# Two-layer transformer trunk with split-precision matmuls and gated feed-forward

A Trainium2 kernel in Tile, and a series of changes to it. Each change is traced through the code, then its result is given.

Weight blocks stream over `nc.sync` into `wf` tiles. Unless a piece is native, `split` turns it into a rounded half `wh` and a remainder `wl`, and the tensor engine multiplies both with split activations, such as those in `xhl`, accumulating in three `mm` banks or in named banks. `run` walks the list of pieces, and every `hook()` emits at most one split fragment, advances all side generators by one step and flushes at most one pending evacuation. Evacuations are held back until `norm_gen` sets `norm["ready"]`; most start with `fsum`, where the scalar engine copies half of a bank into a `tb` tile and, one step later, the vector engine adds the other half into a `ta` tile. Tile dependencies order the engines, and slots are reused when the last reader is done.

## The inputs

The reference program's inputs, by name, type and shape:

~~~text
x: float32 [1, 256, 2048]
rel_bias: float32 [32, 8]
norm_mix: float32 [2, 2048]
norm_ffn: float32 [2, 2048]
norm_final: float32 [2048]
ev_w_in: float32 [1, 2048, 4616]
ev_b_forget: float32 [1, 8]
ev_sinks: float32 [1, 8]
ev_w_out: float32 [1, 2048, 2048]
od_w_in: float32 [1, 2048, 6696]
od_cmp_pos: float32 [1, 2, 32, 128]
od_cmp_w1: float32 [1, 2, 4096, 256]
od_cmp_w2: float32 [1, 2, 256, 128]
od_conv_w: float32 [1, 4, 3072]
od_a_log: float32 [1, 8]
od_dt_bias: float32 [1, 8]
od_gdn_norm: float32 [1, 128]
od_w_out: float32 [1, 2048, 2048]
ffn_w_up: float32 [2, 2048, 11264]
ffn_conv_w: float32 [2, 3, 5632]
ffn_conv_b: float32 [2, 5632]
ffn_w_down: float32 [2, 5632, 2048]
~~~

## The kernel

This version passes the check below. Parts that the changes do not touch are left out, as marked.

~~~python
from contextlib import ExitStack
import numpy as np
import concourse.bass as bass
import concourse.tile as tile
from concourse import mybir
from concourse._compat import with_exitstack
F32 = mybir.dt.float32
F32R = mybir.dt.float32r
I32 = mybir.dt.int32
AF = mybir.ActivationFunctionType
ALU = mybir.AluOpType
PSUM = bass.MemoryType.PSUM
DRAM = bass.MemoryType.DRAM
T = 256
DM = 2048
KT = 16
DFF = 5632
HT = DFF // 128
HH = HT // 2
SCALE = 128 ** -0.5
EPS = 1e-6
NEG = -1e30
DEPTH = 2
NW = 3
PF = (1,)
WI = 2
YR = 4
S1 = 2
S2 = 4
FO = 4
WF = 1
# ... lines 32 to 35 left out
WC = 1
WN = 2
WQ = 3
FR = 4
FF = 2
W0 = 5
WP = 2
WE = 4
WT = 4
WS = 3
WARM = 9
def _t5_bucket(dist):
    n = np.maximum(dist, 0)
    lr = np.log(np.maximum(n, 1).astype(np.float32) / np.float32(16)) / np.float32(np.log(128 / 16))
    large = np.minimum(16 + (lr * np.float32(16)).astype(np.int32), 31)
    return np.where(n < 16, n, large)
def _pack(parts):
    off, cols, o = {}, [], 0
    for name, a in parts:
        b = np.zeros((128, a.shape[1]), np.float32)
        b[:a.shape[0]] = a
        cols.append(b)
        off[name] = (o, a.shape[1])
        o += a.shape[1]
    return np.ascontiguousarray(np.concatenate(cols, 1)), off
def _consts():
# ... lines 62 to 77 left out
    pj = p % 64
    blk = (p[:, None] // 64) == (p[None, :] // 64)
    lv, lvt = [], []
    for s in (1, 2, 4, 8, 16, 32):
# ... lines 82 to 97 left out
    c3, o3 = _pack([
        ("btri", (blk & (p[:, None] <= p[None, :])).astype(f)),
        ("half", np.stack([p < 64, p >= 64], 1).astype(f)),
        ("swap", ((p[:, None] + 64) % 128 == p[None, :]).astype(f)),
# ... lines 102 to 105 left out
_VEC = {}
# ... lines 107 to 111 left out
def trunk(ctx, tc, a, out):
    nc = tc.nc
    V, A, G, P = nc.vector, nc.scalar, nc.gpsimd, nc.tensor
    ctx.enter_context(tc.manual_schedule())
    keep = ctx.enter_context(tc.tile_pool(name="keep", bufs=1))
    tmp = ctx.enter_context(tc.tile_pool(name="tmp", bufs=2))
    psm = ctx.enter_context(tc.tile_pool(name="psm", bufs=3, space=PSUM))
    pss = ctx.enter_context(tc.tile_pool(name="pss", bufs=1, space=PSUM))
    dram = ctx.enter_context(tc.tile_pool(name="dram", bufs=1, space=DRAM))
    def big(tag, shape, dt=F32, name=None):
        return keep.tile(shape, dt, tag=tag, name=name or tag)
    def bank(tag):
        return pss.tile([128, 512], F32, tag=tag, name=tag)
    loads, pieces, sides = [], [], []
    state = {"fr": FR, "nl": 0, "ns": 0, "i": 0}
    wf_tiles, sp_tiles = {}, {}
    def issue_load(l):
        src, n = loads[l]
        if callable(src):
            wf_tiles[l] = src()
            return
        t = tmp.tile([128, 2048], F32, tag="wf", name="wf", bufs=3)
        nc.sync.dma_start(t[:, :n], src)
        wf_tiles[l] = t
    def split(i):
        pc = pieces[i]
        t = wf_tiles[pc["load"]]
        if "parts" in pc:
            wh = tmp.tile([128, 1024], F32R, tag="wh", name="wh", bufs=NW)
            wl = tmp.tile([128, 1024], F32R, tag="wl", name="wl", bufs=NW)
            for k in pc["rows"]:
                frags.append(lambda k=k: split_x(k, 0))
            for o, c, n, e in pc["parts"]:
                def piece(o=o, c=c, n=n, e=e):
                    A.copy(wh[:, c:c + n], t[:, o:o + n])
                    e.tensor_tensor(wl[:, c:c + n], t[:, o:o + n], wh[:, c:c + n].bitcast(F32), op=ALU.subtract)
                frags.append(piece)
            sp_tiles[i] = (wh, wl)
            return
        w = t[:, pc["off"]:pc["off"] + pc["n"]]
        if pc["native"]:
            sp_tiles[i] = (w, None)
            return
        wh = tmp.tile([128, 1024], F32R, tag="wh", name="wh", bufs=NW)
        wl = tmp.tile([128, 1024], F32R, tag="wl", name="wl", bufs=NW)
        n = pc["n"]
        fr = pc["fr"]
        m = n // fr
        def part(c, e):
            A.copy(wh[:, c], w[:, c])
            e.tensor_tensor(wl[:, c], w[:, c], wh[:, c].bitcast(F32), op=ALU.subtract)
        for q in range(fr):
            frags.append(lambda c=slice(q * m, q * m + m if q < fr - 1 else n),
                         e=G if i > 12 and fr == 4 and q in PF else V: part(c, e))
        sp_tiles[i] = (wh, wl)
    frags = []
    def settle():
        while frags:
            frags.pop(0)()
    def step_sides():
        for s in list(sides):
            s[1] -= 1
            if s[1] > 0 or (s[2] is not None and not s[2]()):
                continue
            advance(s)
    def advance(s):
        try:
            r = next(s[0])
        except StopIteration:
            sides.remove(s)
            s[3] = True
            return
        s[2] = r if callable(r) else None
        s[1] = 0 if callable(r) else r
    def side(gen, now=False):
        s = [gen, 0, None, False]
        if now:
            sides.insert(0, s)
            advance(s)
        else:
            sides.append(s)
        return s
    ready = {}
    def start(fn, ps, key):
        g = fn(ps)
        if g is not None:
            s = side(g, True)
            if key is not None:
                ready[key] = s
    def need(key):
        s = ready.pop(key, None)
        if s is not None:
            drain(s)
    def drain(s):
        while not s[3]:
            if s[2] is not None:
                assert s[2]()
            advance(s)
    pending = []
    norm = {"ready": True}
    def flush():
        if pending and norm["ready"]:
            pending.pop(0)()
    def room(n):
        while len(pending) > n:
            flush()
            step_sides()
    def run():
        while state["i"] < len(pieces):
            i = state["i"]
            while state["ns"] < len(pieces) and state["ns"] < i + NW:
                l = pieces[state["ns"]]["load"]
                while state["nl"] < len(loads) and state["nl"] <= l + 2:
                    issue_load(state["nl"])
                    state["nl"] += 1
                split(state["ns"])
                state["ns"] += 1
            pc = pieces[i]
            if pc["pre"]:
                pc["pre"]()
            wh, wl = sp_tiles.pop(i)
            pc["mm"](wh, wl)
            settle()
            for fn in pc["after"] if isinstance(pc["after"], list) else [pc["after"]]:
                if fn:
                    pending.append(fn)
                    flush()
            state["i"] += 1
    def add_piece(load, off, n, mm, after=None, pre=None, native=False):
        pieces.append(dict(load=load, off=off, n=n, mm=mm, after=after, pre=pre, native=native, fr=state["fr"]))
    def hook():
        if frags:
            frags.pop(0)()
        step_sides()
        flush()
    def f_job(src, nk, rhs, evac, pre=None, key=None, tag=None, one=False):
        box = {}
        k0 = 0
        first = True
        while k0 < nk:
            lk = min(16, nk - k0)
            loads.append((src[:, k0:k0 + lk, :].rearrange("p k c -> p (k c)"), lk * 128))
            l = len(loads) - 1
            o = 0
            while o < lk:
                n = min(8, lk - o)
                kk = k0 + o
                def mm(wh, wl, kk=kk, n=n):
                    if kk == 0:
                        if not tag:
                            room(2)
                        box["ps"] = bank(tag) if tag else psm.tile([128, 512], F32, tag="mm", name="mm")
                    ps = box["ps"]
                    for q in range(n):
                        k = kk + q
                        xb = rhs(k)
                        c = slice(q * 128, (q + 1) * 128)
                        if one:
                            P.matmul(ps[:, 0:256], wh[:, c], xb[:, 0, :], start=k == 0, stop=False)
                            P.matmul(ps[:, 0:256], wh[:, c], xb[:, 1, :], start=False, stop=False)
                            P.matmul(ps[:, 0:256], wl[:, c], xb[:, 0, :], start=False, stop=k == nk - 1)
                        else:
                            P.matmul(ps, wh[:, c], xb.rearrange("p a t -> p (a t)"), start=k == 0, stop=False)
                            P.matmul(ps[:, 256:512], wl[:, c], xb[:, 0, :], start=False, stop=k == nk - 1)
                        if q % 2 or q == n - 1:
                            hook()
                last = k0 + o + n == nk
                add_piece(l, o * 128, n * 128, mm, (lambda: start(evac, box["ps"], key)) if last else None,
                          pre if first else None)
                first = False
                o += n
            k0 += lk
    def v_job(src, ncol, xs, evac, pre=None):
        box = {}
        per = 1024 // ncol
        k0 = 0
        while k0 < KT:
            lk = min(2 * per, KT - k0)
            loads.append((src[:, k0:k0 + lk, :].rearrange("p k c -> p (k c)"), lk * ncol))
            l = len(loads) - 1
            o = 0
            while o < lk:
                n = min(per, lk - o)
                kk = k0 + o
                def mm(wh, wl, kk=kk, n=n):
                    if kk == 0:
                        room(1)
                        box["ps"] = [psm.tile([128, 512], F32, tag="mm", name="mm") for _ in range(2)]
                    for q in range(n):
                        k = kk + q
                        c = slice(q * ncol, (q + 1) * ncol)
                        for b in range(2):
                            ps = box["ps"][b][:, :ncol]
                            xh = xs(k)[:, 0, b * 128:(b + 1) * 128]
                            xl = xs(k)[:, 1, b * 128:(b + 1) * 128]
                            P.matmul(ps, xh, wh[:, c], start=k == 0, stop=False)
                            P.matmul(ps, xl, wh[:, c], start=False, stop=False)
                            P.matmul(ps, xh, wl[:, c], start=False, stop=k == KT - 1)
                    hook()
                last = kk + n == KT
                add_piece(l, o * ncol, n * ncol, mm, (lambda: evac(box["ps"])) if last else None,
                          pre if kk == 0 else None)
                o += n
            k0 += lk
    def boot_job(src, evacs, rhs, bring):
        box = {}
        nb = len(evacs)
        for c in range(4):
            loads.append((lambda c=c: bring(c), nb * 512))
            for q in range(2):
                def mm(wh, wl, c=c, q=q):
                    if c == q == 0:
                        box["ps"] = [psm.tile([128, 512], F32, tag="mm", name="mm") for _ in range(nb)]
                    for j in range(nb):
                        ps = box["ps"][j]
                        for r in range(2):
                            k = 4 * c + 2 * q + r
                            w = slice((2 * j + r) * 128, (2 * j + r + 1) * 128)
                            xb = rhs(k)
                            P.matmul(ps, wh[:, w], xb.rearrange("p a t -> p (a t)"), start=k == 0, stop=False)
                            P.matmul(ps[:, 256:512], wl[:, w], xb[:, 0, :], start=False, stop=k == KT - 1)
                        hook()
                last = c == 3 and q == 1
                add_piece(len(loads) - 1, 0, nb * 256, mm,
                          [lambda j=j: start(evacs[j], box["ps"][j], None) for j in range(nb)] if last else None)
                pieces[-1]["rows"] = range(4 * c + 2 * q, 4 * c + 2 * q + 2)
                pieces[-1]["parts"] = [(j * 512 + q * 256, j * 256, 256, G if j == 1 else V) for j in range(nb)]
    def load_c(src, pack, tag, parts=128):
        t = big(tag, [128, pack.shape[1]], name=tag)
        nc.sync.dma_start(t, src)
        return t
    ident = c0 = big("c0", [128, 128])
    vec = big("vec", [128, _o])
    ones = big("ones", [128, 128])
    hT = big("hT", [128, KT, T])
    G.memset(ones, 1.0)
    nv = _VEC["g"][1]
    nc.scalar.dma_start(vec[:, :nv], a["vec"][:, :nv])
    A.activation(tmp.tile([128, 2], F32, tag="nv", name="warm")[:, :1], ones[:, :1], AF.Square)
    row = big("row", [128, 32])
    nc.scalar.dma_start(row, bass.AP(tensor=a["row"].tensor, offset=a["row"].offset, ap=[[0, 128], [1, 32]]))
    def vc(name, i, w=1):
        o = _VEC[name][0] + i
        return vec[:, o:o + w]
    def cs(t, pack, name, i=0, w=None, rows=128):
        o, n = pack[1][name]
        return t[:rows, o + i:o + i + (w or n)]
    xhl = big("xhl", [128, KT, 2, T], F32R)
    acc = {}
    def split_x(k, gi):
        g = vc("g", gi * 16 + k)
        A.activation(xhl[:, k, 0], hT[:, k], AF.Copy, scale=g)
        V.scalar_tensor_tensor(xhl[:, k, 1], hT[:, k], g, xhl[:, k, 0].bitcast(F32), op0=ALU.mult, op1=ALU.subtract)
    def squares(k):
        h = hT[:, k]
        if k == 0:
            acc["t"] = tmp.tile([128, T], F32, tag="acc", name="acc", bufs=1)
            A.activation(acc["t"], h, AF.Square)
        else:
            q = tmp.tile([128, T], F32, tag="sq", name="sq", bufs=1)
            A.activation(q, h, AF.Square)
            gadd(acc["t"], acc["t"], q)
        acc["n"] = k + 1
    def gmul(out, x, y):
        G.tensor_tensor(out, x, y, op=ALU.mult)
    def gadd(out, x, y):
        G.tensor_tensor(out, x, y, op=ALU.add)
    def rsqrt(y, v, n, it=3):
        t = tmp.tile([128, 16], F32, tag="rs", name="rs", bufs=2)[:, :n]
        V.tensor_scalar(t.bitcast(I32), v.bitcast(I32), 1, None, op0=ALU.logical_shift_right)
        V.tensor_scalar(y.bitcast(I32), t.bitcast(I32), -1.0, float(0x5f3759df), op0=ALU.mult, op1=ALU.add)
        for _ in range(it):
            yield
            V.scalar_tensor_tensor(t, y, -0.5, y, op0=ALU.mult, op1=ALU.mult)
            V.tensor_tensor(t, t, v, op=ALU.mult)
            V.scalar_tensor_tensor(y, t, 1.5, y, op0=ALU.add, op1=ALU.mult)
    def rsqrt_now(*x):
        for _ in rsqrt(*x):
            pass
    R = {}
    def norm_gen(scaled=False, w=4):
        yield lambda: acc.get("n") == KT
        yield w
        acc["n"] = 0
        ps = bank("s4")
        for b in range(2):
            P.matmul(ps[:, b:b + 1], acc["t"][:, b * 128:(b + 1) * 128], ones[:, 0:1], start=True, stop=True)
        v = tmp.tile([128, 2], F32, tag="nv", name="nv")
        col = tmp.tile([128, 2], F32, tag="rcol", name="rcol")
        V.tensor_scalar(v, ps[:, 0:2], 1.0 / DM, EPS, op0=ALU.mult, op1=ALU.add)
        rsqrt_now(col, v, 2)
        yield 2 * w
        ps = bank("s4")
        for b in range(2):
            P.transpose(ps[:, b * 128:(b + 1) * 128], col[:, b:b + 1].to_broadcast([128, 128]), ident)
        bc = tmp.tile([128, T], F32, tag="rbc", name="rbc", bufs=1)
        A.copy(bc, ps[:, :T])
        R["col"], R["bc"] = col, bc
        if scaled:
            bs = tmp.tile([128, T], F32, tag="rbs", name="rbs", bufs=1)
            A.activation(bs, ps[:, :T], AF.Copy, scale=SCALE)
            R["bs"] = bs
        norm["ready"] = True
    def fsum(ps):
        tb = tmp.tile([128, T], F32, tag="tb", name="tb", bufs=2)
        A.copy(tb, ps[:, T:2 * T])
        yield WF
        t = tmp.tile([128, T], F32, tag="ta", name="ta", bufs=2)
        V.tensor_tensor(t, ps[:, :T], tb, op=ALU.add)
        return t
    def to_res(k, gi, scaled):
        def ev(ps):
            t = yield from fsum(ps)
            e = V if k > 12 else G
            if scaled:
                e.tensor_tensor(t, t, R["bc"], op=ALU.mult)
            e.tensor_tensor(hT[:, k], hT[:, k], t, op=ALU.add)
            if gi == "none":
                return
            y = YR if k < 12 else 2
            yield 4 if scaled else y
            if gi is not None:
                split_x(k, gi)
                yield y
            squares(k)
        return ev
    fin = {}
    def to_out(k):
        g = vc("g", 64 + k)
        def ev(ps):
# ... lines 442 to 444 left out
            if k == KT - 1:
# ... lines 446 to 448 left out
                t = tmp.tile([128, T], F32, tag="ta", name="ta", bufs=2)
                V.tensor_tensor(t, ps[:, :T], R["bc"], op=ALU.mult)
                V.tensor_tensor(t, t, hT[:, k], op=ALU.add)
                q = tmp.tile([128, T], F32, tag="sq", name="sq", bufs=1)
# ... lines 453 to 460 left out
            squares(k)
            A.activation(o, hT[:, k], AF.Copy, scale=g)
        return ev
    def xk(k):
        need(("x", k))
        return xhl[:, k]
    def hsplit(dst_h, dst_l, ps, eng=None):
        A.copy(dst_h, ps)
        (eng or V).tensor_tensor(dst_l, ps, dst_h.bitcast(F32), op=ALU.subtract)
    def softplus(x, n, name):
        t = [tmp.tile([128, n], F32, tag=f"sp{q}", name=f"sp{q}", bufs=1) for q in range(5)]
# ... lines 472 to 484 left out
        res = tmp.tile([128, n], F32, tag=name, name=name, bufs=1)
# ... lines 486 to 489 left out
    rb = tmp.tile([32, 8], F32, tag="rb", name="rb", bufs=1)
    nc.scalar.dma_start(rb, a["rel_bias"])
    scr = [dram.tile([8, 384], F32, name=f"scr{q}") for q in range(2)]
    def bias_gen():
        yield 34
        ps = bank("s0")
        P.matmul(ps[:8, :384], rb, cs(cb, _CB, "onehot", rows=32), start=True, stop=True)
        brow = []
        for q, m in enumerate(("mask_a", "mask_c")):
            brow.append(tmp.tile([8, 384], F32, tag=f"E{q}", name="brow", bufs=1))
            V.tensor_tensor(brow[q], ps[:8, :384], cs(cb, _CB, m, rows=8), op=ALU.add)
        for q in range(2):
            yield 4
            nc.scalar.dma_start(scr[q], brow[q])
        yield 16
        state["bias"] = True
    def load_bias(q, h, tag):
        t = tmp.tile([128, T], F32, tag=tag, name="bias", bufs=1)
        r = scr[q]
        nc.scalar.dma_start(t, bass.AP(tensor=r.tensor, offset=r.offset + h * 384 + 1, ap=[[1, 128], [1, T]]))
        return t
    def last_keys(t, n):
        return bass.AP(tensor=t.tensor, offset=t.offset + n - 1, ap=[t.ap[0], [-1, n]])
    def small(tag, n, bufs=1):
        return tmp.tile([128, n], F32, tag=tag, name=tag, bufs=bufs)
    def head_gen(h, tags, u, q, k, v, add1, add0, oT, extra=None, sink=None):
        S = bank(tags[0])
        last = extra is None
        P.matmul(S[:, 0:T], q[:, 128:256], k, start=True, stop=last)
        if extra:
            el, er = extra
            P.matmul(S[:, 0:T], el[:, 128:256], er, start=False, stop=True)
        P.matmul(S[:, T:384], q[:, 0:128], k[:, 0:128], start=True, stop=last)
        if extra:
            P.matmul(S[:, T:384], el[:, 0:128], er[:, 0:128], start=False, stop=True)
        yield 2
        E = tmp.tile([128, 512], F32, tag=f"E{u}", name="E", bufs=1)
# ... lines 527 to 550 left out
        PT = tmp.tile([128, 512], F32, tag=f"PT{u}", name="PT", bufs=1)
# ... lines 552 to 558 left out
    def even_mixer():
# ... lines 560 to 577 left out
        lsd = tmp.tile([128, 2, 40], F32, tag="lsd", name="lsd", bufs=1)
        G.memset(lsd, 0.0)
        crow = tmp.tile([40, T], F32, tag="cT0", name="crow", bufs=1)
        def c_gen():
# ... lines 582 to 593 left out
            done["c"] = True
        def ev_q(h):
            def ev(ps):
                t = yield from fsum(ps)
                gmul(qa[:, h], t, R["bs"])
                done["qa"] += 1
            return ev
        def ev_k(g):
            def ev(ps):
                t = yield from fsum(ps)
                gmul(ka[:, g], t, R["bc"])
            return ev
        def ev_vaf(ps):
            for b in range(2):
                A.activation(va[:, b], ps[b][:, :256], AF.Copy, scale=R["col"][:, b:b + 1])
                V.scalar_tensor_tensor(fx[:, b * 8:b * 8 + 8], ps[b][:, 256:264], R["col"][:, b:b + 1], bf,
                                       op0=ALU.mult, op1=ALU.add)
            done["va"] = 1
            side(c_gen())
        def ev_vb(n):
            def ev(ps):
                for b in range(2):
                    A.activation(vb[:, b, n * 512:(n + 1) * 512], ps[b], AF.Copy, scale=R["col"][:, b:b + 1])
                done["vb"] += 1
            return ev
        qk = {}
        def ev_qkb(h, j):
            def ev(ps):
                t = yield from fsum(ps)
                if j == 0:
                    qk[h] = tmp.tile([128, 2, T], F32, tag=f"n{h % 4}", name="qkb", bufs=1)
                gmul(qk[h][:, j], t, R["bs"] if j == 0 else R["bc"])
                done["qb"] += j
            return ev
        def a_gen():
            for h in range(8):
                yield lambda: done["qa"] > h and done["va"] and state.get("bias")
                if h == 0:
                    nxt = load_bias(0, 0, "bias0")
# ... lines 633 to 640 left out
        def ep(h):
            G.tensor_copy(el[h % 2][0:8], ident[0:8, h:h + 1].to_broadcast([8, T]))
            V.tensor_scalar(el[h % 2][32:40], crow[32:40], ident[32:40, 32 + h:33 + h], None, op0=ALU.mult)
        def b_gen():
            nonlocal oB
            for h in range(8):
                yield lambda: done["qb"] > h and done["c"]
                if h == 0:
                    oB = big("t16_1", [128, 8, 2, T], F32R, name="oB")
# ... lines 650 to 656 left out
                                    causal, causal[:, 128:], oB[:, h], extra=(e, er))
        x = xk
        wF, wV0, wV1 = a["w_evF"], a["w_evV0"], a["w_evV1"]
        blk = iter(range(3, 26))
        boot_job(wF[0:3], [ev_k(0), ev_k(1), ev_q(0)], lambda k: xhl[:, k], lambda c: bring(c, wF))
        for h in range(1, 8):
            f_job(wF[next(blk)], 16, x, ev_q(h), tag={1: "s2", 2: "s3"}.get(h))
            if h == 2:
                v_job(wV0, 264, x, ev_vaf)
        ag = side(a_gen())
        for n in range(2):
            v_job(wV1[n], 512, x, ev_vb(n))
        for h in range(8):
            for j in range(2):
                f_job(wF[next(blk)], 16, x, ev_qkb(h, j))
        bg = side(b_gen())
        wo = a["w_evO"]
        for n in range(16):
            f_job(wo[n, :, 0:8], 8, lambda k: oA[:, k], to_res(n, "none", False),
                  pre=(lambda: drain(ag)) if n == 0 else None)
        state["fr"] = FO
        for n in range(16):
            f_job(wo[n, :, 8:16], 8, lambda k: oB[:, k], to_res(n, 2, False), key=("x", n),
                  pre=(lambda: drain(bg)) if n == 0 else None)
    def ffn(l, gi_next):
        wu, wd = a[f"w_up{l}"], a[f"w_dn{l}"]
        state["fr"] = FF
        def hid(half):
            ts = [big("t8_0", [128, 4, 2, T], F32R, name="hid0"), big("t8_1", [128, 4, 2, T], F32R, name="hid1"),
                  big("t8_2", [128, 4, 2, T], F32R, name="hid2"), big("t16_0", [128, 8, 2, T], F32R, name="hid3"),
                  big("t4", [128, 2, 2, T], F32R, name="hid4")]
            return [t[:, q] for t in ts for q in range(t.shape[1])]
        for half in range(2):
            box = {}
            for jj in range(HH):
                j = half * HH + jj
                def ev_u(ps, jj=jj, half=half, box=box):
                    if jj == 0:
                        box["h"] = hid(half)
                    tb = tmp.tile([128, T], F32, tag="tb", name="tb", bufs=2)
                    A.copy(tb, ps[:, T:2 * T])
                    u = tmp.tile([128, T], F32, tag=f"n{jj % 2}", name="u", bufs=1)
                    V.tensor_tensor(u, ps[:, :T], tb, op=ALU.add)
                    box["u"] = u
                def ev_g(ps, jj=jj, j=j, box=box, half=half):
                    u = box["u"]
                    t = yield from fsum(ps)
                    gp = tmp.tile([128, T + 4], F32, tag=f"E{j % 2}", name="gp", bufs=1)
                    G.memset(gp[:, 0:2], 0.0)
                    gmul(gp[:, 2:T + 2], t, R["bc"])
                    yield 4
                    cw = lambda i: vc("fcw", (l * 3 + i) * HT + j)
                    c = tmp.tile([128, T], F32, tag=f"PT{j % 2}", name="cv", bufs=1)
                    A.activation(c, gp[:, 2:T + 2], AF.Identity, scale=cw(2), bias=vc("fcb", l * HT + j))
                    V.scalar_tensor_tensor(c, gp[:, 1:T + 1], cw(1), c, op0=ALU.mult, op1=ALU.add)
                    V.scalar_tensor_tensor(c, gp[:, 0:T], cw(0), c, op0=ALU.mult, op1=ALU.add)
                    yield 2
                    A.activation(c, c, AF.Silu)
                    gmul(u, u, c)
                    yield 2
                    d = box["h"][jj]
                    hsplit(d[:, 0], d[:, 1], u)
                f_job(wu[2 * j], 16, xk, ev_u)
                f_job(wu[2 * j + 1], 16, xk, ev_g, key=("hid", half, jj))
            def hk(k, half=half, box=box):
                need(("hid", half, k))
                return box["h"][k]
            for n in range(16):
                if half and gi_next is None:
                    f_job(wd[half, n], HH, hk, to_out(n), one=n == KT - 1)
                else:
                    f_job(wd[half, n], HH, hk,
                          to_res(n, gi_next if half else "none", True), key=("x", n) if half else None)
    def start_norm(scaled=False, w=4):
        def f():
            norm["ready"] = False
            side(norm_gen(scaled, w))
        return f
    def last_after(fn):
        pc = pieces[-1]
        prev = pc["after"]
        def f():
            prev()
            fn()
        pc["after"] = f
    def odd_mixer():
        state["fr"] = FR
        c2 = c3 = qc = ksw = vsw = oC = gba = gsb = kc = vcc = sc = w2 = hid = ngh = gd_v = None
        done = {"qc": 0, "cmp": False, "tok": False, "nsa": 0, "xpe": 0}
        inv_done, scan_done, v_done, carry, cnt, oD, xpe = {}, {}, {}, {}, {}, {}, {}
        v4 = lambda t: t.rearrange("p (a b) -> p a b", a=4)
        def setup():
# ... lines 749 to 757 left out
            hid = big("chid", [128, 2, 2, 32])
            kvs = big("t8_2", [128, 2048], name="kvs")
            ksw = kvs[:, 0:1024].rearrange("p (g s t) -> p g s t", g=2, s=2)
            vsw = kvs[:, 1024:2048].rearrange("p (b s c) -> p b s c", b=2, s=2)
# ... lines 762 to 783 left out
        def tok_gen():
# ... lines 785 to 796 left out
            bg = tmp.tile([128, 2, 2, 8], F32, tag="bg", name="bg", bufs=1)
# ... lines 798 to 803 left out
            bx = tmp.tile([128, 2, 2, 8], F32, tag="bx", name="bx", bufs=1)
            V.tensor_copy(bx.rearrange("p b s h -> p (b s h)"), ps[:, :32])
            gp = tmp.tile([128, 4, 4], F32, tag="gpl", name="gpl", bufs=1)
# ... lines 807 to 828 left out
        def ev_v0(ps):
            for b in range(2):
                A.activation(vsw[:, b, 0], ps[b][:, :256], AF.Copy, scale=R["col"][:, b:b + 1])
                V.tensor_scalar(gba[:, b], ps[b][:, 256:296], R["col"][:, b:b + 1], None, op0=ALU.mult)
            side(tok_gen())
        def ev_v1(ps):
            for b in range(2):
                A.activation(vsw[:, b, 1], ps[b][:, :256], AF.Copy, scale=R["col"][:, b:b + 1])
        def ev_cmp(j, g):
            def ev(ps):
                t = yield from fsum(ps)
                tk = tmp.tile([128, T], F32, tag=f"E{g}", name="kcm", bufs=1)
                gmul(tk, t, R["bc"])
                yield 2
                if g == 0:
                    xpe[j] = [tmp.tile([128, 16, 2, 16], F32, tag=f"n{2 * j + q}", name="xpe", bufs=1)
# ... lines 845 to 853 left out
        def cmp_piece(j, q, box={}):
            loads.append((a["cw1"][j, :, q * 8:q * 8 + 8, :].rearrange("p k c -> p (k c)"), 2048))
            def mm(w, _):
                if q == 0:
                    wait_for(lambda: done["xpe"] >= 2 * j + 2)
                box["ps"] = psm.tile([128, 512], F32, tag="mm", name="mm")
                for r in range(2):
                    for g in range(4):
                        p = q * 8 + r * 4 + g
                        P.matmul(box["ps"][g * 32:g * 32 + 32, 0:256],
                                 xpe[j][p // 16][:, p % 16].rearrange("p g c -> p (g c)"),
                                 w[:, (r * 4 + g) * 256:(r * 4 + g + 1) * 256],
                                 start=r == 0, stop=r == 1, tile_position=(0, g * 32))
                hook()
            def after():
                if q == 0:
                    xpe[j, "s"] = tmp.tile([128, T], F32, tag=f"bias{j}", name="cpa", bufs=1)
                    A.copy(xpe[j, "s"], box["ps"][:, 0:256])
                else:
                    V.tensor_tensor(xpe[j, "s"], box["ps"][:, 0:256], xpe[j, "s"], op=ALU.add)
                if q == 3:
                    side(cmp_gen(xpe[j, "s"], j))
# ... lines 876 to 902 left out
        def nsa_gen(u, tag, tE, tP, tC, tB):
# ... lines 904 to 907 left out
            while heads:
# ... lines 909 to 915 left out
                CT = big(tC, [16, T], name="cT") if tC[0] == "g" else tmp.tile([16, T], F32, tag=tC, name="cT", bufs=1)
                yield 2
                for qb in range(2):
                    q = qc[:, h, qb * 128:qb * 128 + 128]
                    n = 128 * (qb + 1)
                    S = bank(tag)
# ... lines 922 to 932 left out
                    E = tmp.tile([128, 512], F32, tag=tE, name="En", bufs=1)
# ... lines 934 to 956 left out
                    PT = tmp.tile([128, 512], F32, tag=tP, name="PTn", bufs=1)
# ... lines 958 to 971 left out
        def ev_conv(h, s):
            p, hh = divmod(h, 2)
            def ev(ps):
                if hh == 0 and s == 2:
                    wait_for(lambda: p < 2 or v_done.get(p - 2))
                return conv(ps)
            def conv(ps):
                kq, vT = gd_v["kq"][p], gd_v["vT"][p % 2]
                t = yield from fsum(ps)
                gp = tmp.tile([128, T + 4], F32, tag=("E0", "E1", "n2")[s], name="gp", bufs=1)
# ... lines 982 to 985 left out
                c = tmp.tile([128, T], F32, tag=("PT0", "PT1", "n3")[s], name="cv", bufs=1)
# ... lines 987 to 999 left out
        def ev_z(h):
            p, hh = divmod(h, 2)
            def ev(ps):
                wait_for(lambda: scan_done.get(p) and (h or len(scan_done) == 4))
                if h == 0:
                    oD["t"] = big("t16_1", [128, 8, 2, T], F32R, name="oD")
                return zz(ps)
            def zz(ps):
                t = yield from fsum(ps)
                z = tmp.tile([128, T], F32, tag=f"E{1}", name="z", bufs=1)
                gmul(z, t, R["bc"])
                yield 2
                th = tmp.tile([128, T], F32, tag="sq", name="th", bufs=1)
# ... lines 1013 to 1025 left out
        def inv_gen(p, ta, tb):
            yield lambda: cnt.get(p, 0) == 6 and done["tok"] and (p < 2 or scan_done.get(p - 2))
            K, vT = gd_v["kq"][p], gd_v["vT"][p % 2]
            S_ = lambda n: sc[n][:, p]
# ... lines 1030 to 1045 left out
            for w, t in enumerate((tk, tq)):
                for c in range(4):
                    sq = tmp.tile([128, 128], F32, tag="gsq", name="gsq", bufs=1)
# ... lines 1049 to 1062 left out
            rg = tmp.tile([128, 8, 64], F32, tag="gsq", name="grg", bufs=1)
# ... lines 1064 to 1071 left out
            D = big("g0", [128, 4, 64], name="gD")
# ... lines 1073 to 1083 left out
            M = big("g1", [128, 4, 64], name="gM")
            V.tensor_tensor(M, v4(pr[:, 256:512]), D, op=ALU.mult)
            gmul(M, M, bc4(k2("strict")))
            U = big("g2", [128, 4, 64], name="gU")
            AT = gd_v["AT"][p % 2]
# ... lines 1089 to 1092 left out
            X = gd_v["X"][p % 2]
# ... lines 1094 to 1097 left out
            def pairmm(ps, l, r):
                for c in range(4):
                    for e in range(2):
                        q = slice(e * 64, e * 64 + 64)
                        P.matmul(ps[q, c], l[q, c], r[q, c], start=True, stop=True)
            def part(t, h, s):
                if h is None:
                    return t.rearrange("p c (g s) -> p c g s", s=s)
                return t.rearrange("p c (g t s) -> p c g t s", t=2, s=s)[:, :, :, h]
# ... lines 1107 to 1110 left out
            L = big("g1", [128, 4, 64], name="gL")
            A.copy(L, v4(pl[:, 0:256]))
            lv = lambda i_: bc4(k2("lt", i_ * 64, 64))
            Ls = tmp.tile([128, 4, 64], F32, tag="gLs", name="gLs", bufs=1)
            gmul(Ls, L, lv(1))
            yield 2
            XT = big("g0", [128, 4, 64], name="gXT")
            V.tensor_tensor(XT, L, lv(0), op=ALU.mult)
            V.tensor_tensor(XT, XT, bc4(k2("id2")), op=ALU.add)
            for i_ in range(1, 6):
# ... lines 1121 to 1124 left out
                Y = big("g2", [128, 4, 64], name="gY")
                A.copy(Y, py)
                if i_ < 5:
                    Ls = tmp.tile([128, 4, 64], F32, tag="gLs", name="gLs", bufs=1)
# ... lines 1129 to 1139 left out
        def scan_gen(p, ta, tb):
            yield lambda: inv_done.get(p)
            K, Kt, bV, X, AT, sR, so = carry.pop(p)
            S_ = lambda n: sc[n][:, p]
            St = None
            ss = small("gss", 4, 1)
            O = gd_v["O"][p]
            yield 2
            for c in range(4):
                if c:
# ... lines 1150 to 1154 left out
                    Rr = tmp.tile([128, 128], F32, tag="gR", name="gR", bufs=1)
                    V.scalar_tensor_tensor(Rr, pq[:, 0:128], sR[:, c:c + 1], bV[:, c], op0=ALU.mult, op1=ALU.add)
                    qs = tmp.tile([128, 128], F32, tag="gqs", name="gqs", bufs=1)
# ... lines 1158 to 1165 left out
                vn = tmp.tile([128, 128], F32, tag="gvn", name="gvn", bufs=1)
                A.copy(vn, pv[:, 0:128])
                yield WS
                if c < 3:
# ... lines 1170 to 1173 left out
                    Sn = tmp.tile([128, 2, 128], F32, tag="gS", name="gS")
# ... lines 1175 to 1191 left out
                sqo = tmp.tile([128, 128], F32, tag="gqs", name="gsqo", bufs=1)
# ... lines 1193 to 1210 left out
            OT = O.rearrange("p a (b c) -> p a b c", b=2)
# ... lines 1212 to 1215 left out
        def ev_kk(s, g):
            def ev(ps):
                t = yield from fsum(ps)
                gmul(ksw[:, g, s], t, R["bc"])
            return ev
        def ev_qc(h):
            def ev(ps):
                t = yield from fsum(ps)
                gmul(qc[:, h], t, R["bs"])
                done["qc"] += 1
            return ev
        def inv_chain():
            for p in range(4):
                yield from inv_gen(p, "s0", "s1")
        def scan_chain():
            for p in range(4):
                yield from scan_gen(p, "s2", "s3")
        heads = list(range(8))
        nsa = []
        def start_gdn():
            side(inv_chain())
            side(scan_chain())
        def start_nsa():
            nonlocal qc
            qc = big("t8_1", [128, 8, T], name="qc")
            for q in ((0, "s0", "n0", "n2", "g0", "bias0"), (1, "s1", "n1", "n3", "g1", "bias1"),
                      (2, "s2", "E0", "PT0", "g2", "gLs")):
                nsa.append(side(nsa_gen(*q)))
        def wait_for(c):
            while not c():
                step_sides()
        def f_next(n, ev, **kw):
            f_job(wF[n], 16, x, ev, **kw)
        kcmp, vcmp, ksel, kwin, qcb, qkv, zb = 0, 2, 4, 6, 8, 16, 40
        for h in range(8):
# ... lines 1251 to 1270 left out
        def od(k):
            need(("z", k))
            return oD["t"][:, k]
        for n in range(16):
            f_job(wo[n, :, 8:16], 8, od, to_res(n, "none", False))
        state["fr"] = FO
        for n in range(16):
            f_job(wo[n, :, 0:8], 8, lambda k: oC[:, k], to_res(n, 3, False), key=("x", n),
                  pre=(lambda: wait_for(lambda: done["nsa"] == 8)) if n == 0 else None)
    late = [(c0, a["c0"]), (vec[:, nv:], a["vec"][:, nv:])]
    wf3 = big("t8_2", [128, 2048], name="wf3")
    sqs = [big("t8_0", [128, 8, T], name="sqs"), big("t8_1", [128, 8, T], name="sqs")]
    def first_gen():
        f = lambda t: t.rearrange("p a t -> p (a t)")
        s = [f(sqs[q // 2][:, 4 * (q % 2):4 * (q % 2) + 4]) for q in range(4)]
        h = lambda q: f(hT[:, 4 * q:4 * q + 4])
        yield 8
        gmul(s[0], h(0), h(0))
        yield 5
        gmul(s[1], h(1), h(1))
        yield 5
        A.activation(s[2], h(2), AF.Square)
        yield 4
        V.tensor_add(s[0], s[0], s[1])
        yield 2
        V.tensor_mul(s[3], h(3), h(3))
        yield 1
        V.tensor_add(s[2], s[2], s[3])
        yield 1
        V.tensor_add(s[0], s[0], s[2])
        yield 1
        V.tensor_add(s[0][:, 0:512], s[0][:, 0:512], s[0][:, 512:1024])
        acc["t"] = tmp.tile([128, T], F32, tag="acc", name="acc", bufs=1)
        V.tensor_add(acc["t"], s[0][:, 0:256], s[0][:, 256:512])
        yield 1
        acc["n"] = KT
    def bring(c, src):
        if c < 3:
            t = tmp.tile([128, 2048], F32, tag="wf", name="wf", bufs=3)
        else:
            t = wf3
        w = t[:, 0:1536].rearrange("p (j x) -> p j x", j=3)
        for q in range(2) if c == 0 else (None,):
            k, n = (4 * c, 4) if q is None else (2 * q, 2)
            nc.sync.dma_start(hT[:, k:k + n], a["x"][:, k:k + n])
            nc.sync.dma_start(w[:, :, (k % 4) * 128:(k % 4 + n) * 128],
                              src[0:3, :, k:k + n, :].rearrange("j p k c -> p j (k c)"))
        return t
    def boot(gi):
        dummy = bank("s4")
        for _ in range(WARM):
            P.matmul(dummy[:, 0:128], ones, ones, start=True, stop=True)
        for c in range(4):
            issue_load(c)
        for d, s in late:
            nc.sync.dma_start(d, s)
        state["nl"] = 4
        for i in range(2):
            split(i)
            settle()
        state["ns"] = 2
    side(first_gen())
    side(bias_gen())
    start_norm(True, 3)()
    even_mixer()
    last_after(start_norm())
    ffn(0, 1)
# ... lines 1338 to 1344 left out
    for b in range(2):
        P.matmul(fps[:, b:b + 1], fin["sq"][:, b * 128:(b + 1) * 128], ones[:, 0:1], start=False, stop=b == 1)
    v = tmp.tile([128, 2], F32, tag="nv", name="nv")
    col = tmp.tile([128, 2], F32, tag="rcol", name="rcol")
# ... lines 1349 to 1353 left out
    bs = tmp.tile([128, T], F32, tag="rbc", name="bs", bufs=1)
    A.copy(bs, bc)
    o = fin["o"]
    wide = lambda t, n: t[:, None, :].to_broadcast([128, n, T])
    for q, (k, n) in enumerate(((0, 1), (1, 3), (4, 4), (8, 5))):
        V.tensor_tensor(o[:, k:k + n], o[:, k:k + n], wide(bc, n), op=ALU.mult)
        (nc.scalar, nc.sync)[q % 2].dma_start(out[:, k:k + n], o[:, k:k + n])
        if q == 0:
            gmul(o[:, 13:16], o[:, 13:16], wide(bs, 3))
        if q == 2:
            nc.scalar.dma_start(out[:, 13:16], o[:, 13:16])
def _fblk(w):
    k, n = w.shape
    return np.ascontiguousarray(w.reshape(k // 128, 128, n // 128, 128).transpose(2, 1, 0, 3))
def _vblk(w):
    k, n = w.shape
    return np.ascontiguousarray(w.reshape(k // 128, 128, n).transpose(1, 0, 2))
# ... lines 1371 to 1407 left out
def _build(arrays):
    import concourse.bacc as _bacc
    nc = _bacc.Bacc("TRN2", target_bir_lowering=False, num_devices=1)
    aps = {n: nc.dram_tensor(f"in_{n}_dram", v.shape, mybir.dt.from_np(v.dtype), kind="ExternalInput").ap()
           for n, v in arrays.items()}
    out = nc.dram_tensor("out_0_dram", (128, KT, T), F32, kind="ExternalOutput").ap()
    with tile.TileContext(nc) as tc:
        trunk(tc, aps, out)
    return nc
def kernel(**inputs):
    from concourse.bass_utils import run_bass_kernel_spmd as _run
    arrays = _layout(inputs)
    nc = _build(arrays)
    r = _run(nc, [{f"in_{n}_dram": v for n, v in arrays.items()}], core_ids=[0])
    o = np.asarray(r.results[0]["out_0_dram"])
    return np.ascontiguousarray(o.transpose(1, 0, 2).reshape(DM, T).T)[None]
~~~

## The check

Each version is built for the chip and then run in the instruction-level simulator with its race detector on. The run must end, and the outputs must be finite and agree with the reference within bounds. A version can fail by a data race (a PSUM bank conflict among them), a semaphore race, a deadlock, NaN or inf, wrong values, a read of memory that it has not written, or a refusal by the build. The simulator fills memory that was never written with NaN and refuses most reads of bytes that still belong to an earlier tile. Tile gives a tile its slot at its first write; tiles of one tag take their slots in the order in which the code first writes them, while other ready work may be reordered; a deadlock over slots is found when the kernel is built.

## Change 1, to the kernel above

~~~diff
--- before.py
+++ after.py
@@ -727,10 +727,10 @@
                 else:
                     f_job(wd[half, n], HH, hk,
                           to_res(n, gi_next if half else "none", True), key=("x", n) if half else None)
-    def start_norm(scaled=False, w=4):
+    def start_norm(scaled=False):
         def f():
             norm["ready"] = False
-            side(norm_gen(scaled, w))
+            side(norm_gen(scaled))
         return f
     def last_after(fn):
         pc = pieces[-1]
@@ -1278,37 +1278,32 @@
             f_job(wo[n, :, 0:8], 8, lambda k: oC[:, k], to_res(n, 3, False), key=("x", n),
                   pre=(lambda: wait_for(lambda: done["nsa"] == 8)) if n == 0 else None)
     late = [(c0, a["c0"]), (vec[:, nv:], a["vec"][:, nv:])]
-    wf3 = big("t8_2", [128, 2048], name="wf3")
     sqs = [big("t8_0", [128, 8, T], name="sqs"), big("t8_1", [128, 8, T], name="sqs")]
     def first_gen():
         f = lambda t: t.rearrange("p a t -> p (a t)")
         s = [f(sqs[q // 2][:, 4 * (q % 2):4 * (q % 2) + 4]) for q in range(4)]
-        h = lambda q: f(hT[:, 4 * q:4 * q + 4])
-        yield 8
-        gmul(s[0], h(0), h(0))
-        yield 5
-        gmul(s[1], h(1), h(1))
-        yield 5
-        A.activation(s[2], h(2), AF.Square)
-        yield 4
-        V.tensor_add(s[0], s[0], s[1])
-        yield 2
-        V.tensor_mul(s[3], h(3), h(3))
-        yield 1
-        V.tensor_add(s[2], s[2], s[3])
-        yield 1
+        yield 24
+        for q in range(4):
+            h = f(hT[:, 4 * q:4 * q + 4])
+            if q % 2:
+                V.tensor_mul(s[q], h, h)
+                G.tensor_tensor(s[q - 1], s[q - 1], s[q], op=ALU.add)
+            else:
+                A.activation(s[q], h, AF.Square)
+            yield 1
+        yield 3
         V.tensor_add(s[0], s[0], s[2])
         yield 1
         V.tensor_add(s[0][:, 0:512], s[0][:, 0:512], s[0][:, 512:1024])
         acc["t"] = tmp.tile([128, T], F32, tag="acc", name="acc", bufs=1)
         V.tensor_add(acc["t"], s[0][:, 0:256], s[0][:, 256:512])
-        yield 1
+        yield 2
         acc["n"] = KT
     def bring(c, src):
         if c < 3:
             t = tmp.tile([128, 2048], F32, tag="wf", name="wf", bufs=3)
         else:
-            t = wf3
+            t = big("t8_2", [128, 2048], name="wf3")
         w = t[:, 0:1536].rearrange("p (j x) -> p j x", j=3)
         for q in range(2) if c == 0 else (None,):
             k, n = (4 * c, 4) if q is None else (2 * q, 2)
@@ -1331,7 +1326,7 @@
         state["ns"] = 2
     side(first_gen())
     side(bias_gen())
-    start_norm(True, 3)()
+    start_norm(True)()
     even_mixer()
     last_after(start_norm())
     ffn(0, 1)
~~~

The change rewrites first_gen to start after 24 steps with a different engine split, drops the w argument of start_norm, and allocates the t8_2 tile inside bring. Two things are to be checked: whether acc["t"] holds all sixteen squared rows when acc["n"] becomes KT, and whether the evacuations pending until norm["ready"] drain through room without a circular wait on tb or psm slots.

The loop gives each q four rows, `hT[:, 4 * q:4 * q + 4]`, as 1024 columns, so q 0 to 3 cover all sixteen. `s[0]` takes in `s[1]`, `s[2]` takes in `s[3]`, then `s[0]` takes in `s[2]`, and two halving adds fold 1024 columns into the 256 of `acc["t"]`. `acc["n"] = KT` runs two steps after the last add is emitted, so the sum is complete.

Forty hooks precede `v_job`'s `room(1)`: 24 in `boot_job` and 16 for h 1 and 2. `acc["n"]` is set at step 35 and `norm_gen` needs 4 and 8 more, so `norm["ready"]` comes at step 47, in the seventh pass of `room`, with five entries pending. Until then `flush` does nothing and `step_sides` supplies the steps.

In each later pass `flush` emits one `A.copy` into `tb`, and the `step_sides` behind it, with `WF = 1`, emits that tile's add. Four passes leave one entry. Every copy finds its slot's earlier reader already emitted, and all three `mm` tiles are evacuated before `v_job`'s first matmul.

Verdict: it passes the check.

Result: the version passed the check.

## Change 2, on top of change 1

~~~diff
--- before.py
+++ after.py
@@ -214,8 +214,10 @@
             pending.pop(0)()
     def room(n):
         while len(pending) > n:
-            flush()
-            step_sides()
+            if norm["ready"]:
+                flush()
+            else:
+                step_sides()
     def run():
         while state["i"] < len(pieces):
             i = state["i"]
@@ -1278,6 +1280,7 @@
             f_job(wo[n, :, 0:8], 8, lambda k: oC[:, k], to_res(n, 3, False), key=("x", n),
                   pre=(lambda: wait_for(lambda: done["nsa"] == 8)) if n == 0 else None)
     late = [(c0, a["c0"]), (vec[:, nv:], a["vec"][:, nv:])]
+    wf3 = big("t8_2", [128, 2048], name="wf3")
     sqs = [big("t8_0", [128, 8, T], name="sqs"), big("t8_1", [128, 8, T], name="sqs")]
     def first_gen():
         f = lambda t: t.rearrange("p a t -> p (a t)")
@@ -1303,7 +1306,7 @@
         if c < 3:
             t = tmp.tile([128, 2048], F32, tag="wf", name="wf", bufs=3)
         else:
-            t = big("t8_2", [128, 2048], name="wf3")
+            t = wf3
         w = t[:, 0:1536].rearrange("p (j x) -> p j x", j=3)
         for q in range(2) if c == 0 else (None,):
             k, n = (4 * c, 4) if q is None else (2 * q, 2)
~~~

The change makes room call either flush or step_sides per pass, depending on norm["ready"], and allocates wf3 once before first_gen instead of inside bring. Two things are to be checked: whether wf3 keeps its t8_2 slot until the last split read, and whether consecutive flushes in room let each fsum add read its tb before the A.copy that reuses that slot.

`wf3` is now one tile object, but a slot is given at first write, which is still the DMA that `bring` issues for c 3. The splits of pieces 6 and 7 read it, and a later `t8_2` tile must wait for those reads. That place holds.

`boot_job` and the jobs for h 1 and 2 make 40 steps. `first_gen` sets `acc["n"]` at step 35, and `norm_gen` needs 4 and 8 more, so `v_job`'s `room(1)` steps from 41 to 47 with five entries pending. Then `norm["ready"]` is true and each pass only flushes. `ev_k(0)`, `ev_k(1)`, `ev_q(0)` and `ev_q(1)` emit four `A.copy` into `tb` with no add between.

Two slots serve the first two copies. The third waits for an add of `ev_k(0)` or `ev_k(1)`. The next `step_sides` starts at the newest side, so `ev_q(1)`'s add writes its `ta` tile first, and the others follow in tag order. That add needs the fourth `tb`, which is written after the third. The wait is circular, and `v_job`'s matmul finds all three `mm` slots held.

Verdict: it deadlocks.

Result: the version deadlocked.

~~~text
DeadlockException: Deadlock detected!
Tile mm_519 (needed by I-521, InstMatmult from kernel.py::309) is waiting for a slot of tag 'mm' (without tag= or offset=, a tile's tag is its name) of pool 'psm' (bufs=3); all of that tag's slots are held by mm_159, mm_160, mm_161.
Tile tb_515 (needed by I-516, InstTensorCopy from kernel.py::419) is waiting for a slot of tag 'tb' (without tag= or offset=, a tile's tag is its name) of pool 'tmp' (bufs=2); all of that tag's slots are held by tb_511, tb_513.
Tile wf_592 (needed by I-593, InstDMACopy from kernel.py::134) is waiting for a slot of tag 'wf' (without tag= or offset=, a tile's tag is its name) of pool 'tmp' (bufs=3); all of that tag's slots are held by wf_354, wf_416, wf_499.
If the tiles on a line above must be live at the same time, raise bufs= for their tag or give some of them another tag.
[cut]
~~~

## Change 3, on top of change 1

~~~diff
--- before.py
+++ after.py
@@ -214,8 +214,10 @@
             pending.pop(0)()
     def room(n):
         while len(pending) > n:
-            flush()
-            step_sides()
+            if norm["ready"]:
+                flush()
+            else:
+                step_sides()
     def run():
         while state["i"] < len(pieces):
             i = state["i"]
@@ -1319,7 +1321,8 @@
             issue_load(c)
         for d, s in late:
             nc.sync.dma_start(d, s)
-        state["nl"] = 4
+        issue_load(4)
+        state["nl"] = 5
         for i in range(2):
             split(i)
             settle()
~~~

The change makes room call either flush or step_sides per pass, depending on norm["ready"], and has boot issue load 4 before the first splits. Two things are to be checked: whether load 4's wf slot is released by readers that need no later nc.sync DMA, and whether the engine order of fsum's tb copies and adds stays free of cycles when room flushes repeatedly.

Loads 0 to 2 fill the three `wf` slots and load 3 sits in `t8_2`, so load 4 waits for load 0's slot. Its readers are the splits of pieces 0 and 1, emitted in `boot`. They read load 0, rows 0 to 3 of `hT` and the first part of `vec`, all queued earlier, so no later `nc.sync` DMA is needed. That place holds.

Forty hooks come before `v_job`'s `room(1)`. `acc["n"]` is set at step 35, and `norm_gen` adds 4 and 8, so `room` steps up to 47 with five entries pending and then only flushes. Four `fsum` starts, for `ev_k(0)`, `ev_k(1)`, `ev_q(0)` and `ev_q(1)`, emit `A.copy` into `tb` back to back.

The third copy needs a slot that `ev_k(0)` or `ev_k(1)` frees by its add. `side` inserts at index 0, so the next `step_sides` emits `ev_q(1)`'s add first, and its `ta` must be written before theirs. It needs the fourth `tb`, behind the third. The wait is circular, and the `mm` slots for `v_job` are never freed.

Verdict: it deadlocks.

Result: the version deadlocked.

~~~text
DeadlockException: Deadlock detected!
Tile mm_519 (needed by I-521, InstMatmult from kernel.py::309) is waiting for a slot of tag 'mm' (without tag= or offset=, a tile's tag is its name) of pool 'psm' (bufs=3); all of that tag's slots are held by mm_161, mm_162, mm_163.
Tile tb_515 (needed by I-516, InstTensorCopy from kernel.py::419) is waiting for a slot of tag 'tb' (without tag= or offset=, a tile's tag is its name) of pool 'tmp' (bufs=2); all of that tag's slots are held by tb_511, tb_513.
Tile wf_592 (needed by I-593, InstDMACopy from kernel.py::134) is waiting for a slot of tag 'wf' (without tag= or offset=, a tile's tag is its name) of pool 'tmp' (bufs=3); all of that tag's slots are held by wf_354, wf_416, wf_499.
If the tiles on a line above must be live at the same time, raise bufs= for their tag or give some of them another tag.
[cut]
~~~

## Change 4, on top of change 1

~~~diff
--- before.py
+++ after.py
@@ -727,10 +727,10 @@
                 else:
                     f_job(wd[half, n], HH, hk,
                           to_res(n, gi_next if half else "none", True), key=("x", n) if half else None)
-    def start_norm(scaled=False):
+    def start_norm(scaled=False, w=4):
         def f():
             norm["ready"] = False
-            side(norm_gen(scaled))
+            side(norm_gen(scaled, w))
         return f
     def last_after(fn):
         pc = pieces[-1]
@@ -1278,6 +1278,7 @@
             f_job(wo[n, :, 0:8], 8, lambda k: oC[:, k], to_res(n, 3, False), key=("x", n),
                   pre=(lambda: wait_for(lambda: done["nsa"] == 8)) if n == 0 else None)
     late = [(c0, a["c0"]), (vec[:, nv:], a["vec"][:, nv:])]
+    wf3 = big("t8_2", [128, 2048], name="wf3")
     sqs = [big("t8_0", [128, 8, T], name="sqs"), big("t8_1", [128, 8, T], name="sqs")]
     def first_gen():
         f = lambda t: t.rearrange("p a t -> p (a t)")
@@ -1297,13 +1298,13 @@
         V.tensor_add(s[0][:, 0:512], s[0][:, 0:512], s[0][:, 512:1024])
         acc["t"] = tmp.tile([128, T], F32, tag="acc", name="acc", bufs=1)
         V.tensor_add(acc["t"], s[0][:, 0:256], s[0][:, 256:512])
-        yield 2
+        yield 1
         acc["n"] = KT
     def bring(c, src):
         if c < 3:
             t = tmp.tile([128, 2048], F32, tag="wf", name="wf", bufs=3)
         else:
-            t = big("t8_2", [128, 2048], name="wf3")
+            t = wf3
         w = t[:, 0:1536].rearrange("p (j x) -> p j x", j=3)
         for q in range(2) if c == 0 else (None,):
             k, n = (4 * c, 4) if q is None else (2 * q, 2)
@@ -1326,7 +1327,7 @@
         state["ns"] = 2
     side(first_gen())
     side(bias_gen())
-    start_norm(True)()
+    start_norm(True, 3)()
     even_mixer()
     last_after(start_norm())
     ffn(0, 1)
~~~

The change gives start_norm a w argument, passes 3 for the first norm, shortens first_gen's last yield to 1, and allocates wf3 before first_gen. Two things are to be checked: whether norm_gen's matmuls read acc["t"] only after its final add, and whether the evacuations drained by room after norm["ready"] release their tb slots in an order the engines can follow.

`first_gen` emits the add into `acc["t"]` at step 33 (1, then 24, four of 1, 3 and 1 more) and sets `acc["n"] = KT` at step 34. `norm_gen` stands after it in `sides`, sees the condition in that same step, and yields 3, so its two matmuls on `acc["t"]` are emitted at step 37. No evacuation, and so no `squares`, has started by then. The read follows the final add in the code, and the tracked dependency orders the engines.

`norm_gen` then yields 6, so `norm["ready"]` comes at step 43. Forty hooks precede `v_job`'s `room(1)`; its first three passes therefore only step, with five entries pending. Each of the next four passes runs `flush()`, which emits one `A.copy` into `tb`, and then `step_sides()`, which emits the add, because `WF = 1`.

In these passes a copy that reuses a `tb` slot comes after the add that reads the older tile, both in the code and in `ta` order. The four passes leave one entry, with the three `mm` tiles evacuated before `v_job`'s matmul. `wf3` is still first written in `bring`.

Verdict: it passes the check.

Result: the version passed the check.

## Change 5, to the kernel above

~~~diff
--- before.py
+++ after.py
@@ -1302,7 +1302,7 @@
         V.tensor_add(s[0][:, 0:512], s[0][:, 0:512], s[0][:, 512:1024])
         acc["t"] = tmp.tile([128, T], F32, tag="acc", name="acc", bufs=1)
         V.tensor_add(acc["t"], s[0][:, 0:256], s[0][:, 256:512])
-        yield 1
+        yield 2
         acc["n"] = KT
     def bring(c, src):
         if c < 3:
~~~

The change lengthens first_gen's last yield from 1 to 2, so acc["n"] becomes KT one step later. Two things are to be checked: whether the evacuations held until norm["ready"] still drain before v_job's room(1) without a circular wait on tb or psm slots, and whether R["col"], R["bc"] and R["bs"] are set before any evacuation reads them.

`boot_job` makes 24 hooks and the jobs for h 1 and 2 make 16. `acc["n"]` is set at step 30 and `norm_gen` with w 3 needs 3 and 6 more, so `norm["ready"]` comes at hook 39, which flushes `ev_k(0)`. Hook 40 emits its add, then flushes `ev_k(1)`. After that piece `run` appends the entry for `ev_q(2)` and flushes `ev_q(0)`. Both `tb` slots now lack their adds, and two entries are pending.

`room(1)` sees 2 entries and flushes `ev_q(1)`, whose `A.copy` needs a third `tb`. `step_sides` starts at the newest side, so it emits the adds of `ev_q(1)`, `ev_q(0)`, `ev_k(1)`, and their `ta` tiles are first written in that order. The first add waits for its copy, the copy for one of the other adds, and those for the first `ta`. `v_job` gets only the `mm` slot of `ev_k(0)`; its second tile waits too.

`norm_gen` fills `R["col"]`, `R["bc"]` and `R["bs"]` before it sets `norm["ready"]`, so the second place holds. The build meets a deadlock.

Verdict: it deadlocks.

Result: the version deadlocked.

~~~text
DeadlockException: Deadlock detected!
Tile tb_519 (needed by I-520, InstTensorCopy from kernel.py::417) is waiting for a slot of tag 'tb' (without tag= or offset=, a tile's tag is its name) of pool 'tmp' (bufs=2); all of that tag's slots are held by tb_511, tb_513.
Tile mm_531 (needed by I-535, InstMatmult from kernel.py::307) is waiting for a slot of tag 'mm' (without tag= or offset=, a tile's tag is its name) of pool 'psm' (bufs=3); all of that tag's slots are held by mm_160, mm_161, mm_530.
Tile wf_592 (needed by I-593, InstDMACopy from kernel.py::134) is waiting for a slot of tag 'wf' (without tag= or offset=, a tile's tag is its name) of pool 'tmp' (bufs=3); all of that tag's slots are held by wf_358, wf_419, wf_515.
If the tiles on a line above must be live at the same time, raise bufs= for their tag or give some of them another tag.
[cut]
~~~

## Change 6, on top of change 1

~~~diff
--- before.py
+++ after.py
@@ -1319,7 +1319,8 @@
             issue_load(c)
         for d, s in late:
             nc.sync.dma_start(d, s)
-        state["nl"] = 4
+        issue_load(4)
+        state["nl"] = 5
         for i in range(2):
             split(i)
             settle()
~~~

The change has boot issue load 4 after the late transfers and sets state["nl"] to 5 before the first splits. Two things are to be checked: whether the wf slot that load 4 takes is released by reads that depend on no later nc.sync DMA, and whether run then issues every remaining load exactly once and before its split.

`bring` takes a `wf` tile for c 0, 1 and 2 and the `t8_2` tile for c 3, so load 4 is the fourth `wf` tile and waits for load 0's slot. The Trainium skill's page "DMA: Bandwidth & Descriptors" says such a wait sits on the issuing sequencer, so it holds back later `nc.sync` DMAs and not the splits on the other engines. Load 0 is read by the splits of pieces 0 and 1, which `boot` emits next. They need load 0, rows 0 to 3 of `hT` from `bring`, and the gains in `vec` from `nc.scalar`, all queued earlier. The slot is released.

`run` issues while `state["nl"] <= l + 2`. Pieces 2 and 3 have load 1 and pieces 4 and 5 load 2, giving limits 3 and 4, and with `nl` at 5 nothing is issued. Piece 6 has load 3, limit 5, so load 5 follows; piece 8 has load 4, limit 6, so load 6 follows. Every issue adds one to `nl`, which nothing lowers. Load 4 is issued once, ahead of piece 8's split, and no hook moves.

Verdict: it passes the check.

Result: the version passed the check.

## Change 7, to the kernel above

~~~diff
--- before.py
+++ after.py
@@ -491,7 +491,7 @@
     nc.scalar.dma_start(rb, a["rel_bias"])
     scr = [dram.tile([8, 384], F32, name=f"scr{q}") for q in range(2)]
     def bias_gen():
-        yield 34
+        yield 6
         ps = bank("s0")
         P.matmul(ps[:8, :384], rb, cs(cb, _CB, "onehot", rows=32), start=True, stop=True)
         brow = []
@@ -657,9 +657,10 @@
                                     causal, causal[:, 128:], oB[:, h], extra=(e, er))
         x = xk
         wF, wV0, wV1 = a["w_evF"], a["w_evV0"], a["w_evV1"]
-        blk = iter(range(3, 26))
-        boot_job(wF[0:3], [ev_k(0), ev_k(1), ev_q(0)], lambda k: xhl[:, k], lambda c: bring(c, wF))
-        for h in range(1, 8):
+        blk = iter(range(26))
+        for g in range(2):
+            f_job(wF[next(blk)], 16, x, ev_k(g))
+        for h in range(8):
             f_job(wF[next(blk)], 16, x, ev_q(h), tag={1: "s2", 2: "s3"}.get(h))
             if h == 2:
                 v_job(wV0, 264, x, ev_vaf)
~~~

The change replaces the boot_job call in even_mixer with f_job calls over all 26 blocks and shortens bias_gen's first yield to 6. Two things are to be checked: whether hT is loaded and every xhl row written before the first f_job matmul reads it, and whether the four issue_load calls in boot fit the three wf buffers.

The printed code loads `hT` only by `nc.sync.dma_start(hT[:, k:k + n], a["x"][:, k:k + n])` in `bring`, and `bring` is reached only through the callables that `boot_job` puts into `loads`. Without that call every start-up load is a plain slice, and no row of `hT` arrives. `first_gen` is still a side; at step 9 it emits `gmul(s[0], h(0), h(0))`, which reads rows 0 to 3 of `hT`. That is a read of memory never written.

There is a second fault: `split_x` ran from `pc["rows"]`, which is also gone, so the `f_job` matmuls read unwritten `xhl`. They stand earlier in the code, but the first of them waits for load 0's DMA and the `A.copy` of `wh`, while the multiply on G waits for neither. `hT` is therefore met first.

Four loads now share three `wf` slots, and the fourth waits for load 0. `split(0)` and `split(1)` both read load 0 and need nothing queued behind the waiting DMA, so that place holds.

Verdict: it reads memory that it has not written, or goes out of bounds.

Result: the version read memory that it had not written, or went out of bounds.

~~~text
RuntimeError: Attempt to read data for sbuf tensor hT_74 (id: 9) accessed memory that's uninitialized
~~~

## Change 8, to the kernel above

~~~diff
--- before.py
+++ after.py
@@ -1324,7 +1324,8 @@
             issue_load(c)
         for d, s in late:
             nc.sync.dma_start(d, s)
-        state["nl"] = 4
+        issue_load(4)
+        state["nl"] = 5
         for i in range(2):
             split(i)
             settle()
~~~

The change adds issue_load(4) to boot after the late transfers and sets state["nl"] to 5, so one more weight load is queued before the first splits. Two things are to be checked: whether run's load counter neither repeats nor skips a load, and whether the reads that free load 4's wf slot can finish while that DMA waits on nc.sync.

`run` issues loads while `state["nl"] <= l + 2`, where l is the load of the next piece to split. With `nl` at 5, pieces 2 and 3 (load 1, limit 3) and pieces 4 and 5 (load 2, limit 4) issue nothing. Piece 6 (load 3, limit 5) issues load 5 and piece 8 (load 4, limit 6) issues load 6. `nl` rises by one per issue and starts one past the last load that `boot` issued, so no load is repeated or skipped, and load 4 is in `wf_tiles` before piece 8 is split.

Loads 0 to 2 hold the three `wf` slots, while load 3 uses `wf3`. Load 4 therefore waits on `nc.sync` until load 0 has been read by the splits of pieces 0 and 1. `boot` emits those right after it. They read load 0, rows 0 to 3 of `hT`, and `vec[:, :nv]`, which comes over `nc.scalar`; the `nc.sync` transfers among these stand ahead of load 4. The `late` transfers are ahead of it too. The reads finish, the slot frees, and the hook count stays as it was.

Verdict: it passes the check.

Result: the version passed the check.
